# A change to a kernel

A Trainium2 kernel in raw Bass. Each change is traced through the code before it is run; then its result is given, and at the end why.

## The inputs

From the reference program:

~~~python
D_MODEL = 1024
BATCH = 1
SEQ = 1024
DEPTH = 2
DEC_BATCH = 8
DEC_SEQ = 16
PAST_LEN = 128
CHUNK = 64
Q_BLOCK = 128
N_MIXERS = 2
N_MLA = (DEPTH + 1) // 2
N_SB = DEPTH // 2
MLA_HEADS = 8
MLA_NOPE = 128
MLA_ROPE = 64
MLA_V = 128
MLA_Q_LORA = 512
MLA_KV_LORA = 256
MLA_IN = MLA_Q_LORA + MLA_KV_LORA + MLA_ROPE
ROPE_THETA = 10000.0
SB_HEADS = 16
SB_HEAD_DIM = 64
SB_WIDTH = SB_HEADS * SB_HEAD_DIM
D_FF = 4 * D_MODEL
EPS = 1e-6
kernel_name = 'hybrid_mla_stickbreaking_streaming_step'
_drawn_inputs = setup_inputs
def setup_inputs(seed: int = 0) -> dict:
    key = jax.random.key(seed)
    ks = jax.random.split(key, 24)
    f32 = jnp.float32
    def w(k, shape, fan_in):
        return jax.random.normal(k, shape, f32) * (fan_in ** -0.5)
    def gain(k, shape):
        return 1.0 + 0.1 * jax.random.normal(k, shape, f32)
    return {
        'x_prompt': jax.random.normal(ks[0], (BATCH, SEQ, D_MODEL), f32),
        'x_sample': jax.random.normal(ks[1], (DEC_BATCH, DEC_SEQ, D_MODEL), f32),
        'cache_mla_ckv': jax.random.normal(ks[2], (N_MLA, DEC_BATCH, PAST_LEN, MLA_KV_LORA), f32),
        'cache_mla_krope': jax.random.normal(ks[3], (N_MLA, DEC_BATCH, PAST_LEN, MLA_ROPE), f32),
        'cache_sb_k': jax.random.normal(ks[4], (N_SB, DEC_BATCH, PAST_LEN, SB_HEADS, SB_HEAD_DIM), f32),
        'cache_sb_v': jax.random.normal(ks[5], (N_SB, DEC_BATCH, PAST_LEN, SB_HEADS, SB_HEAD_DIM), f32),
        'norm_mix': gain(ks[6], (DEPTH, D_MODEL)),
        'norm_mlp': gain(ks[7], (DEPTH, D_MODEL)),
        'norm_final': gain(ks[8], (D_MODEL,)),
        'mla_w_in': w(ks[9], (N_MLA, D_MODEL, MLA_IN), D_MODEL),
        'mla_g_q': gain(ks[10], (N_MLA, MLA_Q_LORA)),
        'mla_w_qb': w(ks[11], (N_MLA, MLA_Q_LORA, MLA_HEADS * (MLA_NOPE + MLA_ROPE)), MLA_Q_LORA),
        'mla_g_kv': gain(ks[12], (N_MLA, MLA_KV_LORA)),
        'mla_w_kvb': w(ks[13], (N_MLA, MLA_KV_LORA, MLA_HEADS * (MLA_NOPE + MLA_V)), MLA_KV_LORA),
        'mla_w_o': w(ks[14], (N_MLA, MLA_HEADS * MLA_V, D_MODEL), MLA_HEADS * MLA_V),
        'sb_w_in': w(ks[15], (N_SB, D_MODEL, 3 * SB_WIDTH), D_MODEL),
        'sb_w_o': w(ks[16], (N_SB, SB_WIDTH, D_MODEL), SB_WIDTH),
        'mlp_w_up': w(ks[17], (DEPTH, D_MODEL, D_FF), D_MODEL),
        'mlp_w_down': w(ks[18], (DEPTH, D_FF, D_MODEL), D_FF),
    }
def setup_inputs(seed=0):
    import zlib
    import numpy as np
    out = dict(_drawn_inputs(seed))
    spreads = {}
    factors = {'mla_g_q': 3.319}
    for name, (base, spread) in spreads.items():
        noise = np.random.default_rng([zlib.crc32(name.encode()), seed]).standard_normal(out[name].shape)
        drawn = base * np.exp(spread * noise) if base else spread * noise
        out[name] = __import__('jax').numpy.asarray(drawn.astype(out[name].dtype))
    for name, factor in factors.items():
        out[name] = (out[name] * factor).astype(out[name].dtype)
    return out
~~~

## The kernel

This version passes the check below. Parts that the changes do not touch are left out, as marked.

~~~python
from contextlib import ExitStack
import numpy as np
import concourse.bass as bass
from concourse import mybir
F32 = mybir.dt.float32
F32R = mybir.dt.float32r
BF16 = mybir.dt.bfloat16
ACT = mybir.ActivationFunctionType
ALU = mybir.AluOpType
AX = mybir.AxisListType
P = 128
D_MODEL = 1024
KT = D_MODEL // P
SEQ = 1024
DEC_BATCH, DEC_SEQ, PAST = 8, 16, 128
NPT = SEQ // P
NT = NPT + 1
TOK = NT * P
HEADS, NOPE, ROPE, VDIM = 8, 128, 64, 128
Q_LORA, KV_LORA = 512, 256
QT, CT = Q_LORA // P, KV_LORA // P
MLA_IN = Q_LORA + KV_LORA + ROPE
SB_HEADS, SB_DIM = 16, 64
D_FF = 4 * D_MODEL
EPS = 1e-6
# ... lines 26 to 31 left out
GQ = 2 * P
def semaphores(nc, names):
    return {n: nc.alloc_semaphore(n) for n in names.split()}
def f32(ap):
    return ap.bitcast(F32)
def product(pe, out, w, m, start, stop):
    pe.matmul(out, w[0], m[0], start=start, stop=False)
    pe.matmul(out, w[0], m[1], start=False, stop=False)
    return pe.matmul(out, w[1], m[0], start=False, stop=stop)
def swap_halves(ap, heads):
    return ap.rearrange("p (h i c) -> p h i c", h=heads, i=2)[:, :, ::-1, :]
class Signal:
    def __init__(self, nc, name, credit=0):
        self.sem, self.credit = nc.alloc_semaphore(name), credit
    def start(self, engine):
        engine.sem_inc(self.sem, self.credit)
    def wait(self, engine, count):
        engine.wait_ge(self.sem, count + self.credit)
def mla_input_stage(nc, io, scratch):
    with nc.cleanup_on_exit(), ExitStack() as ctx:
        def sb(name, shape, dt=F32):
            return ctx.enter_context(nc.sbuf_tensor(name, shape, dt))
        x_in = [sb(f"a_x{u}", [P, D_MODEL]) for u in range(2)]
        square_junk = sb("a_junk", [P, D_MODEL])
        xn = sb("a_xn", [P, D_MODEL])
# ... lines 57 to 61 left out
        h_t = [[sb(f"a_h{u}{s}", [P, KT, P], F32R) for s in "hl"] for u in range(2)]
        w_in = sb("a_winh", [P, KT, MLA_IN], F32R)
# ... lines 64 to 67 left out
        w_in = [w_in, sb("a_winl", [P, KT, MLA_IN], F32R)]
# ... lines 69 to 80 left out
        rs = sb("a_rs", [P, NT, 3])
        half = sb("a_half", [P, 1])
        bank = ctx.enter_context(nc.psum_tensor("a_ps", [P, 8, 512], F32))
# ... lines 84 to 90 left out
        ident = io["ident"]
# ... lines 92 to 95 left out
        w_lo = [s["a_w_lo_pool"], s["a_w_lo_dve"]]
# ... lines 97 to 99 left out
        block = ctx.enter_context(nc.Block())
# ... lines 101 to 185 left out
            def weights_hi(n):
                act.wait_ge(w_arrived[n], 16)
                raw, hi, _ = pieces[n]
                act.copy(hi, raw).then_inc(s["a_w_hi"], 1)
# ... lines 190 to 230 left out
            def weights_rest(n):
                pool.wait_ge(s["a_w_hi"], n + 1)
                raw, hi, lo = pieces[n]
                pool.tensor_tensor(lo, raw, f32(hi), ALU.subtract).then_inc(w_lo[0], 1)
# ... lines 235 to 288 left out
            def weights_rest(n):
                dve.wait_ge(s["a_w_hi"], n + 1)
                raw, hi, lo = pieces[n]
                dve.tensor_tensor(lo, raw, f32(hi), ALU.subtract).then_inc(w_lo[1], 1)
# ... lines 293 to 406 left out
    first = P if keys == 640 else 0
    chunks, at = [], first
# ... lines 409 to 419 left out
STEPS = 2 * NPT
# ... lines 421 to 428 left out
        def sb(name, shape, dt=F32):
            return ctx.enter_context(nc.sbuf_tensor(name, shape, dt))
        wq_raw = sb("b_wq_raw", [P, QT, 2, NOPE])
        wkv_raw = sb("b_wkv_raw", [P, CT, 2, NOPE + VDIM])
        wq = [sb(f"b_wq{s}", [P, QT, 2, NOPE], F32R) for s in "hl"]
        wkv = [sb(f"b_wkv{s}", [P, CT, 2, NOPE + VDIM], F32R) for s in "hl"]
        qn = [sb(f"b_qn{s}", [P, 2, TOK], F32R) for s in "hl"]
        kn = [sb(f"b_kn{s}", [P, 2, SEQ], F32R) for s in "hl"]
        v = [sb(f"b_v{s}", [P, NPT, 2 * VDIM], F32R) for s in "hl"]
        qr = sb("b_qr", [P, 2, SEQ], F32R)
        prob = [sb(f"b_p{u}", [P, SEQ]) for u in range(3)]
        pt = [[sb(f"b_pt{u}{s}", [P, NPT, GQ], F32R) for s in "hl"] for u in range(2)]
        o_st = [sb(f"b_o{u}", [P, GQ]) for u in range(2)]
        stat = sb("b_stat", [P, STEPS, 4])
        bank = ctx.enter_context(nc.psum_tensor("b_ps", [P, 8, 512], F32))
        score = [bank[:, 2 * u:2 * u + 2, :].rearrange("p b c -> p (b c)") for u in range(2)]
        cqT, ckvT, krT, ident = io["cqT"], io["ckvT"], io["krT"], io["ident"]
        def signal(name, credit=0):
            return Signal(nc, name, credit)
        wq_in, wkv_in, qr_in = signal("b_wq_in"), signal("b_wkv_in"), signal("b_qr_in")
        w_hi, w_lo = signal("b_w_hi"), signal("b_w_lo")
# ... lines 450 to 455 left out
        recip, normed = signal("b_recip"), signal("b_normed")
# ... lines 457 to 466 left out
        block = ctx.enter_context(nc.Block())
# ... lines 468 to 490 left out
            def body(i, more_weights, more_pairs):
                for g in range(GROUPS - 1):
                    store(i, g)
                if more_weights:
                    w_lo.wait(sp, 2 * (i + 2))
                    load_weights(i + 2)
                if more_pairs:
                    s_done.wait(sp, STEPS * (i + 1))
                    load_rotary(i + 1)
                store(i, GROUPS - 1)
# ... lines 501 to 510 left out
            def weights_hi(i):
                wq_in.wait(act, 32 * (i + 1))
                act.copy(wq[0][:], wq_raw[:]).then_inc(w_hi.sem, 1)
                wkv_in.wait(act, 16 * (i + 1))
                act.copy(wkv[0][:], wkv_raw[:]).then_inc(w_hi.sem, 1)
# ... lines 516 to 578 left out
            def weights_lo(i):
                w_hi.wait(dve, 2 * i + 1)
                dve.tensor_tensor(wq[1][:], wq_raw[:], f32(wq[0][:]), ALU.subtract).then_inc(w_lo.sem, 1)
                w_hi.wait(dve, 2 * i + 2)
                dve.tensor_tensor(wkv[1][:], wkv_raw[:], f32(wkv[0][:]), ALU.subtract).then_inc(w_lo.sem, 1)
# ... lines 584 to 726 left out
def mla_sample_stage(nc, io, scratch):
    assert (PAST + DEC_SEQ - 1) // CHUNK <= PAST // CHUNK
    with nc.cleanup_on_exit(), ExitStack() as ctx:
        def sb(name, shape, dt=F32):
            return ctx.enter_context(nc.sbuf_tensor(name, shape, dt))
        def signal(name, credit=0):
            return Signal(nc, name, credit)
# ... lines 734 to 746 left out
        stat = sb("c_stat", [P, DEC_BATCH, 4])
        bank = ctx.enter_context(nc.psum_tensor("c_ps", [P, 8, 512], F32))
        q_smp, ckvT, krT, ident = io["q_smp"], io["ckvT"], io["krT"], io["ident"]
        SMP = slice(SEQ, TOK)
        w_in, cache_in, qr_loaded, qr_ready = (signal(f"c_{n}") for n in ("w", "cache", "qrl", "qrr"))
# ... lines 752 to 754 left out
        recip, normed, t_done, t_out = (signal(f"c_{n}") for n in ("rc", "nd", "t", "to"))
        pv_done, lat_out, o_done, o_out, stored = (signal(f"c_{n}") for n in ("pv", "lo", "o", "oo", "st"))
        block = ctx.enter_context(nc.Block())
        @block.sync
        def _(sp):
            sp.dma_start(w_kvb[:].rearrange("p k h c -> p k (h c)"),
                         io["mla_w_kvb"][0].rearrange("(k p) n -> p k n", p=P)).then_inc(w_in.sem, 16)
            sp.dma_start(qr_in[:], scratch["qr"][:, :, SMP].rearrange("h p c -> p h c")).then_inc(
                qr_loaded.sem, 16)
            for dst, src in ((cache_c[:], io["cache_mla_ckv"][0].rearrange("b s c -> s b c")),
                             (cache_r[:, :, 0, :], io["cache_mla_krope"][0].rearrange("b s c -> s b c")),
                             (cache_r[:, :, 1, :], io["cache_mla_krope"][0].rearrange("b s c -> s b c")),
                             (new_c[:], io["new_s_ckv"][0].rearrange("b s c -> s b c"))):
                sp.dma_start(dst, src).then_inc(cache_in.sem, 16)
            o_out.wait(sp, 2)
            sp.dma_start(scratch["oT"][:, :, SMP].rearrange("h p c -> p h c"), o_all[:]).then_inc(
                stored.sem, 16)
            stored.wait(sp, 16)
# ... lines 773 to 907 left out
class NormToFeatures:
    def __init__(self, nc, ctx, name, x, gain, xn, junk, h_t, bank, ident):
        self.x, self.gain, self.xn, self.junk, self.h_t, self.bank = x, gain, xn, junk, h_t, bank
        self.ident = ident
        self.stat = ctx.enter_context(nc.sbuf_tensor(f"{name}_stat", [P, NT, 3], F32))
        self.half = ctx.enter_context(nc.sbuf_tensor(f"{name}_half", [P, 1], F32))
        self.squared, self.mean, self.rs, self.normed, self.turned, self.hi, self.lo, self.half_set = (
            Signal(nc, f"{name}_{n}") for n in ("sq", "mean", "rs", "xn", "xt", "hi", "lo", "half"))
    def act_squares(self, act, t):
        if t >= 1:
            self.squared.wait(act, t)
        act.activation(self.junk[:], self.x[:, t, :], ACT.Square,
                       accum_out=self.stat[:, t, 0:1]).then_inc(self.squared.sem, 1)
    def pool_start(self, pool):
        pool.memset(self.half[:], -0.5).then_inc(self.half_set.sem, 1)
        self.half_set.wait(pool, 1)
    def pool_inverse_rms(self, pool, t):
        self.squared.wait(pool, t + 1)
        pool.tensor_scalar(self.stat[:, t, 1:2], self.stat[:, t, 0:1], 1.0 / D_MODEL, EPS,
                           ALU.mult, ALU.add).then_inc(self.mean.sem, 1)
# ... lines 928 to 936 stand in the diff
    def pe_transposes(self, pe, t):
        self.normed.wait(pe, t + 1)
        for b in range(2):
            if t >= 2:
                self.lo.wait(pe, 2 * (t - 2) + b + 1)
            for c in range(4):
                k = 4 * b + c
                last = pe.transpose(self.bank[:, 2 * (t % 2) + b, c * P:(c + 1) * P],
                                    self.xn[t % 2][:, k * P:(k + 1) * P], self.ident[:])
            last.then_inc(self.turned.sem, 1)
    def _bank(self, t, b):
        return self.bank[:, 2 * (t % 2) + b, :].rearrange("p (k c) -> p k c", k=4)
    def act_hi(self, act, t):
        for b in range(2):
            self.turned.wait(act, 2 * t + b + 1)
            act.copy(self.h_t[0][:, 4 * b:4 * b + 4, t * P:(t + 1) * P], self._bank(t, b)).then_inc(
                self.hi.sem, 1)
    def dve_lo(self, dve, t):
        for b in range(2):
# ... lines 956 to 962 stand in the diff
    HALVES = 2
    DOWN = NT * HALVES
    O_PIECES = ((0, 1), (1, 3), (3, 6), (6, 9))
    x = io["x"]
    with nc.cleanup_on_exit(), ExitStack() as ctx:
        name = f"m{layer}"
        def sb(n, shape, dt=F32, stack=ctx):
            return stack.enter_context(nc.sbuf_tensor(f"{name}_{n}", shape, dt))
        def signal(n, credit=0):
            return Signal(nc, f"{name}_{n}", credit)
        def split(n, shape, stack=ctx):
            hi = sb(f"{n}h", shape, F32R, stack)
# ... lines 975 to 987 stand in the diff
        w_up.append([sb(f"up1{s}", [P, KT, P], F32R) for s in "hl"])
        up_raw = sb("up_raw", [P, KT, P])
        dn_raw = sb("dn_raw", [P, D_MODEL])
        with ExitStack() as early:
            junk = sb("junk", [P, D_MODEL], BF16, early)
        relu = [sb(f"relu{u}", [P, GROUP]) for u in range(2)]
# ... lines 994 to 999 stand in the diff
        o_hi, o_lo = signal("ohi"), signal("olo")
        up_in, up_hi, up_lo = signal("upin"), signal("uphi"), signal("uplo", 1)
        dn_in, dn_hi, dn_lo = signal("dnin"), signal("dnhi"), signal("dnlo", 1)
# ... lines 1003 to 1008 stand in the diff
            def load_w_o(k):
                sp.dma_start(w_o_t[k][0][:], w_o[k * P:(k + 1) * P, :]).then_inc(w_in[k].sem, 16)
            def load_outputs(g):
                a, b = (t * P for t in O_PIECES[g])
                sp.dma_start(o_raw[:, :, a:b], scratch["oT"][:, :, a:b].rearrange(
# ... lines 1014 to 1016 left out
            for k in range(1, KT):
                load_w_o(k)
            load_outputs(1)
            if load_x:
                sp.dma_start(x[:, 0:NPT, :], io["x_prompt"][0].rearrange("(t p) d -> p t d", p=P)).then_inc(
                    x_in.sem, 16)
                sp.dma_start(x[:, NPT, :], io["x_sample"].rearrange("b s d -> (b s) d")).then_inc(x_in.sem, 16)
            sp.dma_start(gain[:], io["norm_mlp"][layer:layer + 1, :].broadcast_to([P, D_MODEL])).then_inc(
                gain_in.sem, 16)
            for g in range(2, len(O_PIECES)):
# ... lines 1027 to 1038 stand in the diff
            def output_hi(t):
                g = [a <= t < b for a, b in O_PIECES].index(True)
                cols = slice(t * P, (t + 1) * P)
                o_in[g].wait(act, 16)
                act.copy(h_t[0][:, :, cols], o_raw[:, :, cols]).then_inc(o_hi.sem, 1)
            for k in range(KT):
                w_in[k].wait(act, 16)
                act.copy(w_o_t[k][1][0][:], w_o_t[k][0][:]).then_inc(w_hi.sem, 1)
# ... lines 1047 to 1050 left out
            for t in range(NT + 1):
                if t < NT:
                    added.wait(act, HALVES * (t + 1))
                    norm.act_squares(act, t)
# ... lines 1055 to 1061 stand in the diff
                    act.copy(w_up[j % 2][0][:], up_raw[:]).then_inc(up_hi.sem, 1)
                up_split(0)
                up_split(1)
                for j in range(CH):
                    dn_in.wait(act, 16 * (CH * c + j + 1))
                    dn_done.wait(act, DOWN + DOWN * c)
                    act.copy(w_dn[j][0][:], dn_raw[:]).then_inc(dn_hi.sem, 1)
                    for g in range(3):
                        n = 3 * j + g
                        up_done.wait(act, 12 * c + n + 1)
                        sq_done.wait(act, 12 * c + n - 1)
                        act.activation(relu[n % 2][:], bank[:, (n + 2) % 4, 0:GROUP], ACT.Relu).then_inc(
                            relu_done.sem, 1)
                        relu_done.wait(act, 12 * c + n + 1)
                        act.activation(u_t[0][:, j, g * GROUP:(g + 1) * GROUP], relu[n % 2][:],
# ... lines 1077 to 1094 stand in the diff
                                       ALU.subtract).then_inc(up_lo.sem, 1)
                up_rest(0)
                up_rest(1)
                for j in range(CH):
                    dn_hi.wait(pool, CH * c + j + 1)
                    pool.tensor_tensor(w_dn[j][1][:], dn_raw[:], f32(w_dn[j][0][:]), ALU.subtract).then_inc(
# ... lines 1101 to 1106 stand in the diff
            u_lo.start(dve)
            sq_done.start(dve)
            def add(t, half, count):
                n = HALVES * t + half
                dn_done.wait(dve, count + n + 1)
                cols = slice(half * 512, (half + 1) * 512)
                dve.tensor_tensor(x[:, t, cols], bank[:, 4 + n % 3, :], x[:, t, cols], ALU.add).then_inc(
                    added.sem, 1)
            def output_lo(t):
                o_hi.wait(dve, t + 1)
                hi, lo = (h[:, :, t * P:(t + 1) * P] for h in h_t)
                dve.tensor_tensor(lo, o_raw[:, :, t * P:(t + 1) * P], f32(hi), ALU.subtract).then_inc(o_lo.sem, 1)
            output_lo(0)
            for k in range(1, KT, 2):
                w_hi.wait(dve, k + 1)
                raw, (hi, lo) = w_o_t[k]
                dve.tensor_tensor(lo[:], raw[:], f32(hi[:]), ALU.subtract).then_inc(w_lo[1].sem, 1)
            output_lo(1)
            output_lo(2)
            if load_x:
                x_in.wait(dve, 32)
            gain_in.wait(dve, 16)
            for t in range(NT + 2):
                if t < NT:
                    for half in range(HALVES):
                        add(t, half, 0)
                if t + 3 < NT:
                    output_lo(t + 3)
                if 1 <= t <= NT:
# ... lines 1136 to 1142 stand in the diff
                    relu_done.wait(dve, 12 * c + n + 1)
                    u_lo.wait(dve, 12 * c + n - 1)
                    dve.tensor_tensor(sq[n % 2][:], relu[n % 2][:], relu[n % 2][:], ALU.mult).then_inc(
                        sq_done.sem, 1)
                    u_hi.wait(dve, 12 * c + n + 1)
# ... lines 1148 to 1156 stand in the diff
            dn_done.start(pe)
            def down(t, half, w, weights, count, ready=None):
                n = HALVES * t + half
                added.wait(pe, count + n - 2)
                for j, d in enumerate(weights):
                    if ready:
                        ready(j)
                    last = product(pe, bank[:, 4 + n % 3, :], [u[:, j, t * P:(t + 1) * P] for u in w],
                                   [m[:, half * 512:(half + 1) * 512] for m in d], j == 0,
                                   j == len(weights) - 1)
                last.then_inc(dn_done.sem, 1)
            for t in range(NT):
                o_lo.wait(pe, t + 1)
                for half in range(HALVES):
                    down(t, half, h_t, [w for _, w in w_o_t], 0,
                         (lambda k: w_lo[k % 2].wait(pe, k // 2 + 1)) if t == half == 0 else None)
                if t >= 2:
# ... lines 1174 to 1180 stand in the diff
                    up_lo.wait(pe, CH * c + j + 1)
                    if j == 0:
                        norm.lo.wait(pe, 2 * (NT if g == 2 else NT - 1))
                    for k in range(KT):
                        last = product(pe, bank[:, (n + 2) % 4, 0:GROUP], [w[:, k, :] for w in w_up[j % 2]],
                                       [h[:, k, g * GROUP:(g + 1) * GROUP] for h in h_t], k == 0, k == KT - 1)
                    last.then_inc(up_done.sem, 1)
                dn_lo.wait(pe, CH * (c + 1))
                for t in range(NT):
# ... lines 1190 to 1228 stand in the diff
                    rows = scratch["q"]
                else:
                    rows = io[f"new_{'s' if t == NPT else 'p'}_sb_{'k' if kind == 1 else 'v'}"][0].rearrange(
# ... lines 1232 to 1319 stand in the diff
    STEPS = 2 * PAIR_STEPS
    PREPARE_TASKS = [(kind, a, 4 * half, 4) for kind in range(2) for a in range(2) for half in range(2)]
    PREPARE_TASKS[-1:] = [(1, 1, 4, 2), (1, 1, 6, 2)]
    PREPARE = len(PREPARE_TASKS)
# ... lines 1324 to 1336 left out
        pair, _, q = cls.where(n)
# ... lines 1338 to 1343 left out
    def before(cls, n, last=False):
        return sum(len(cls.tasks(m, last)) for m in range(n))
def sb_attention_stage(nc, io, scratch):
# ... lines 1347 to 1349 left out
    with nc.cleanup_on_exit(), ExitStack() as ctx:
        def sb(name, shape, dt=F32):
            return ctx.enter_context(nc.sbuf_tensor(name, shape, dt))
        def signal(name, credit=0):
            return Signal(nc, name, credit)
        raw = [sb(f"e_raw_{x}", [P, NPT, 2, 2, SB_DIM]) for x in "qk"]
        v_raw = sb("e_raw_v", [P, NPT, 2, SB_DIM])
        q_st = [sb(f"e_q{u}", [P, 2, SEQ], F32R) for u in range(2)]
        k_tt = [[sb(f"e_k{u}{s}", [P, 2, SEQ], F32R) for s in "hl"] for u in range(2)]
        v = [[sb(f"e_v{u}{s}", [P, NPT, 3 * SB_DIM], F32R) for s in "hl"] for u in range(2)]
# ... lines 1360 to 1362 left out
        pt = [[sb(f"e_pt{u}{s}", [P, NPT, GQ], F32R) for s in "hl"] for u in range(2)]
        o_st = [sb(f"e_o{u}", [P, GQ]) for u in range(2)]
        zero = sb("e_zero", [P, 1])
        bank = ctx.enter_context(nc.psum_tensor("e_ps", [P, 8, 512], F32))
# ... lines 1367 to 1378 left out
        def operand(pair, index):
# ... lines 1380 to 1384 left out
            hi, lo = (k[:, a, cols] for k in k_tt[pair])
# ... lines 1386 to 1390 left out
        block = ctx.enter_context(nc.Block())
        @block.sync
        def _(sp):
# ... lines 1394 to 1410 left out
            def body(i, last):
                for pair in range(2):
                    for g in range(4):
                        store(i, 4 * pair + g)
                        if g == 1 and not (last and pair == 0) and not (last and pair == 1):
                            v_lo.wait(sp, 2 * i + pair + 2)
                            load_values(2 * i + pair + 2)
                        if g == 2 and not last:
                            t_done.wait(sp, S.PREPARE + TASKS * i + S.before(
                                pair * S.PAIR_STEPS + S.PREPARE_AT[-1] + 1))
                            load_queries_keys(2 * i + pair + 2)
# ... lines 1422 to 1433 left out
        def _(act):
# ... lines 1435 to 1437 left out
            def weights(i, n, last=False):
                first, _, used = score_columns(S.where(n)[2])
# ... lines 1440 to 1446 left out
            def prepare_hi(pair, index, m):
                hi = operand(pair, index)[0]
# ... lines 1449 to 1477 left out
            def body(i, last):
                for n in range(S.STEPS):
                    m = n + S.OUTPUT_LAG
                    if not (last and m >= S.STEPS):
                        step(i, m, last)
                    if n % 4 == 3:
                        output(i, n // 4)
                    if not (last and m >= S.STEPS):
                        transposed_hi(i, m, last)
# ... lines 1487 to 1509 left out
            def body(i, last):
                for n in range(S.STEPS):
                    if not (last and n + S.AHEAD >= S.STEPS):
                        weigh(i, n + S.AHEAD)
# ... lines 1514 to 1555 left out
            def body(i, last):
                for n in range(S.STEPS):
                    if not (last and n + S.AHEAD >= S.STEPS):
                        scan(i, n + S.AHEAD)
                    pair, m = S.where(n)[0], n % S.PAIR_STEPS
                    if m == S.VALUES_AT and not (last and pair == 1):
                        values_lo(2 * i + pair + 1, 1 - pair)
                    transposed_lo(i, n, last)
# ... lines 1564 to 1629 left out
            def body(i, last):
                for n in range(S.STEPS):
                    step(i, n + S.VALUES_LAG, last)
                    if n % 2 == 1:
                        values(i, n // 2, last)
# ... lines 1635 to 1644 left out
def sb_sample_stage(nc, io, scratch):
    PAIRS = SB_HEADS // 2
    HALF = PAIRS // 2
    STEPS = 2 * DEC_BATCH
    ROWS = 2 * DEC_SEQ
    with nc.cleanup_on_exit(), ExitStack() as ctx:
        def sb(name, shape, dt=F32):
            return ctx.enter_context(nc.sbuf_tensor(name, shape, dt))
        def signal(name, credit=0):
            return Signal(nc, name, credit)
# ... lines 1655 to 1668 left out
        bank = ctx.enter_context(nc.psum_tensor("f_ps", [P, 8, 512], F32))
# ... lines 1670 to 1677 left out
        t_done, t_out, pv_done, o_out, stored = (signal(f"f_{n}") for n in ("t", "to", "pv", "oo", "st"))
        block = ctx.enter_context(nc.Block())
# ... lines 1680 to 1697 left out
        def _(pool):
            pool.memset(q_z[:, 0:DEC_BATCH // 2], 0.0).then_inc(zeroed.sem, 1)
        @block.scalar
        def _(act):
            zeroed.wait(act, 2)
            for j in range(2):
                qt_done.wait(act, j + 1)
                for c in range(HALF):
                    for a in range(2):
                        rows, at = slice(a * SB_DIM, (a + 1) * SB_DIM), (2 * c + a) * DEC_SEQ
# ... lines 1708 to 1739 left out
        def _(dve):
# ... lines 1741 to 1755 left out
            def output(n):
                b, half = n // 2, n % 2
                pv_done.wait(dve, n + 1)
                for a in range(2):
                    rows = slice(a * SB_DIM, (a + 1) * SB_DIM)
# ... lines 1761 to 1783 left out
        def _(pe):
            ident = io["ident"]
# ... lines 1786 to 1803 left out
            def scores(n):
                b, half = n // 2, n % 2
# ... lines 1806 to 1815 left out
            def transposes(n):
# ... lines 1817 to 1820 left out
                pe.transpose(bank[0:DEC_SEQ, 4 + n % 2, P:2 * P], take[n % 2][:, PAST:KEYS],
                             ident[:]).then_inc(t_done.sem, 1)
            def values(n):
                b, half = n // 2, n % 2
# ... lines 1825 to 1837 left out
            for n in range(STEPS):
# ... lines 1839 to 1842 left out
                transposes(n)
                if n == 0:
                    new_v_in.wait(pe, 16)
# ... lines 1846 to 1898 stand in the diff
            return ctx.enter_context(nc.sbuf_tensor(name, shape, dt))
        io["ident"] = sb("ident", [P, P])
        io["ident16"] = sb("ident16", [P, P], BF16)
        io["chunk_mask"] = sb("chunk_mask", [P, P], BF16)
        io["causal_mask"] = sb("causal_mask", [P, P + DEC_SEQ], BF16)
        scratch = {
            "qr": nc.dram_tensor("scratch_qr", (HEADS, P, TOK), F32, kind="Internal").ap(),
            "oT": nc.dram_tensor("scratch_oT", (KT, P, TOK), F32, kind="Internal").ap(),
        }
        scratch["q"] = nc.dram_tensor("scratch_q", (TOK, D_MODEL), F32, kind="Internal").ap()
        with ExitStack() as mla:
            io["cqT"] = [mla.enter_context(nc.sbuf_tensor(f"cqT{s}", [P, QT, TOK], F32R)) for s in "hl"]
            io["ckvT"] = [mla.enter_context(nc.sbuf_tensor(f"ckvT{s}", [P, CT, TOK], F32R)) for s in "hl"]
            io["krT"] = [mla.enter_context(nc.sbuf_tensor(f"krT{s}", [P, TOK], F32R)) for s in "hl"]
            mla_input_stage(nc, io, scratch)
            io["q_smp"] = mla.enter_context(nc.sbuf_tensor("q_smp", [P, HEADS, P], F32))
# ... lines 1915 to 1926 stand in the diff
_OUTS = [("y_prompt", (1, SEQ, D_MODEL)), ("y_sample", (DEC_BATCH, DEC_SEQ, D_MODEL)),
         ("new_p_ckv", (1, 1, SEQ, KV_LORA)), ("new_p_krope", (1, 1, SEQ, ROPE)),
         ("new_p_sb_k", (1, 1, SEQ, SB_HEADS, SB_DIM)), ("new_p_sb_v", (1, 1, SEQ, SB_HEADS, SB_DIM)),
# ... lines 1930 to 1932 left out
def shape_constants():
    half = ROPE // 2
    inv = (THETA ** (-np.arange(0, ROPE, 2) / ROPE)).astype(np.float32)
    pos = np.arange(TOK, dtype=np.float32)
# ... lines 1937 to 1939 left out
    def by_tile(a, b):
        both = np.concatenate([a, b], axis=1).reshape(NT, P, 2 * half)
# ... lines 1942 to 1955 left out
    arrays, io = {}, {}
# ... lines 1957 to 1961 left out
    for name, shape in _OUTS:
        io[name] = nc.dram_tensor(name, shape, F32, kind="ExternalOutput").ap()
# ... lines 1964 to 1966 left out
~~~

## The check

Each version is built for the chip and then run in the instruction-level simulator with its race detector on. The run must end, and the outputs must be finite and agree with the reference within bounds. A version can fail by a data race, a semaphore race, a deadlock, NaN or inf, wrong values, a read of memory that it has not written, or a refusal by the build. The simulator fills memory that was never written with NaN and refuses most reads of bytes that still belong to an earlier tile.

## Change 1, to the kernel above

~~~diff
--- before.py
+++ after.py
@@ -928,9 +928,11 @@
         self.mean.wait(pool, t + 1)
         pool.tensor_tensor(self.stat[:, t, 2:3], self.stat[:, t, 1:2], self.half[:],
                            ALU.pow).then_inc(self.rs.sem, 1)
-    def dve_scale(self, dve, t):
+    def dve_scale(self, dve, t, stored=None):
         self.rs.wait(dve, t + 1)
-        if t >= 2:
+        if t >= 2 and stored:
+            stored[t % 2].wait(dve, 16 * (t // 2))
+        elif t >= 2:
             self.turned.wait(dve, 2 * (t - 1))
         dve.scalar_tensor_tensor(out=self.xn[t % 2][:], in0=self.x[:, t, :], scalar=self.stat[:, t, 2:3],
                                  in1=self.gain[:], op0=ALU.mult, op1=ALU.mult).then_inc(self.normed.sem, 1)
@@ -956,7 +958,13 @@
             self.hi.wait(dve, 2 * t + b + 1)
             hi, lo = (h[:, 4 * b:4 * b + 4, t * P:(t + 1) * P] for h in self.h_t)
             dve.tensor_tensor(lo, self._bank(t, b), f32(hi), ALU.subtract).then_inc(self.lo.sem, 1)
-def output_and_mlp_stage(nc, io, scratch, layer, w_o, load_x):
+def tokens_split(nc, ctx, name):
+    hi = ctx.enter_context(nc.sbuf_tensor(f"{name}_h", [P, KT, TOK], F32R))
+    with nc.sbuf_tensor(f"{name}_raw", [P, KT, TOK], F32) as raw:
+        pass
+    return raw, (hi, ctx.enter_context(nc.sbuf_tensor(f"{name}_l", [P, KT, TOK], F32R)))
+def output_and_mlp_stage(nc, io, scratch, layer, w_o, load_x, tokens, next_gain):
+    final = layer == 1
     CH = 4
     CHUNKS = D_FF // (CH * P)
     GROUP = TOK // 3
@@ -975,13 +983,15 @@
             with ExitStack() as before:
                 raw = sb(f"{n}r", shape, F32, before)
             return raw, (hi, sb(f"{n}l", shape, F32R, stack))
-        o_raw, h_t = split("h", [P, KT, TOK])
+        o_raw, h_t = tokens
         w_o_t = [split(f"dn{u}", [P, D_MODEL]) for u in range(CH)]
         w_dn = [w for _, w in w_o_t]
         with ExitStack() as early:
             w_o_t += [split(f"wo{u}", [P, D_MODEL], early) for u in range(CH, KT)]
             gain = sb("gain", [P, D_MODEL], stack=early)
         u_t = [sb(f"u{s}", [P, CH, TOK], F32R) for s in "hl"]
+        with ExitStack() as late:
+            gain_2 = sb("gain2", [P, D_MODEL], stack=late)
         w_up = [[sb(f"up0{s}", [P, KT, P], F32R) for s in "hl"]]
         with ExitStack() as early:
             xn = [sb(f"xn{u}", [P, D_MODEL], stack=early) for u in range(2)]
@@ -994,6 +1004,8 @@
         sq = [sb(f"sq{u}", [P, GROUP]) for u in range(2)]
         bank = ctx.enter_context(nc.psum_tensor(f"{name}_ps", [P, 8, 512], F32))
         norm = NormToFeatures(nc, ctx, f"{name}n", x, gain, xn, junk, h_t, bank, io["ident"])
+        norm_2 = NormToFeatures(nc, ctx, f"{name}f", x, gain_2, xn, junk, h_t, bank, io["ident"])
+        y_out = [signal(f"yout{u}") for u in range(2)]
         x_in, gain_in = signal("x"), signal("gain")
         w_in, o_in = [signal(f"w{k}") for k in range(KT)], [signal(f"o{g}") for g in range(len(O_PIECES))]
         w_hi, w_lo = signal("whi"), [signal("wlo_pool"), signal("wlo_dve")]
@@ -1003,6 +1015,10 @@
         up_done, dn_done = signal("up", 4), signal("dn", 1)
         relu_done, sq_done, u_hi, u_lo = signal("relu", 4), signal("sq", 2), signal("uhi"), signal("ulo", 2)
         added = signal("add", 3)
+        def chunks(engine, body):
+            with engine.Fori(0, CHUNKS - 1) as c:
+                body(c, False)
+            body(CHUNKS - 1, True)
         block = ctx.enter_context(nc.Block())
         @block.sync
         def _(sp):
@@ -1027,12 +1043,25 @@
                 load_outputs(g)
             up_rows = io["mlp_w_up"][layer].rearrange("(k p) f -> p k f", p=P)
             down_rows = io["mlp_w_down"][layer].rearrange("(f p) d -> f p d", p=P)
-            with sp.Fori(0, CHUNKS) as c:
+            def body(c, last):
                 for j in range(CH):
                     up_lo.wait(sp, CH * c + j)
                     sp.dma_start(up_raw[:], up_rows[:, :, bass.ds((CH * c + j) * P, P)]).then_inc(up_in.sem, 16)
                     dn_lo.wait(sp, CH * c + j)
                     sp.dma_start(dn_raw[:], down_rows[CH * c + j]).then_inc(dn_in.sem, 16)
+                if not last:
+                    return
+                up_done.wait(sp, 12 * c + 9)
+                sp.dma_start(gain_2[:], next_gain.broadcast_to([P, D_MODEL])).then_inc(gain_in.sem, 16)
+                if final:
+                    for t in range(NT):
+                        norm_2.normed.wait(sp, t + 1)
+                        rows = io["y_prompt"][0, t * P:(t + 1) * P, :] if t < NPT else \
+                            io["y_sample"].rearrange("b s d -> (b s) d")
+                        sp.dma_start(rows, xn[t % 2][:]).then_inc(y_out[t % 2].sem, 16)
+                    for u in range(2):
+                        y_out[u].wait(sp, 16 * ((NT + 1 - u) // 2))
+            chunks(sp, body)
         @block.scalar
         def _(act):
             relu_done.start(act)
@@ -1055,7 +1084,7 @@
                 if t >= 1:
                     norm.act_hi(act, t - 1)
             norm.turned.wait(act, 2 * NT)
-            with act.Fori(0, CHUNKS) as c:
+            def body(c, last):
                 def up_split(j):
                     up_in.wait(act, 16 * (CH * c + j + 1))
                     up_done.wait(act, 3 * (CH * c + j) - 3)
@@ -1077,18 +1106,28 @@
                                        ACT.Square).then_inc(u_hi.sem, 1)
                     if j + 2 < CH:
                         up_split(j + 2)
+                if not last:
+                    return
+                for t in range(NT + 1):
+                    if t < NT:
+                        added.wait(act, DOWN + DOWN * c + HALVES * (t + 1))
+                        norm_2.act_squares(act, t)
+                    if t >= 1 and not final:
+                        norm_2.act_hi(act, t - 1)
+            chunks(act, body)
         @block.gpsimd
         def _(pool):
             up_lo.start(pool)
             dn_lo.start(pool)
             norm.pool_start(pool)
+            norm_2.pool_start(pool)
             for k in range(0, KT, 2):
                 w_hi.wait(pool, k + 1)
                 raw, (hi, lo) = w_o_t[k]
                 pool.tensor_tensor(lo[:], raw[:], f32(hi[:]), ALU.subtract).then_inc(w_lo[0].sem, 1)
             for t in range(NT):
                 norm.pool_inverse_rms(pool, t)
-            with pool.Fori(0, CHUNKS) as c:
+            def body(c, last):
                 def up_rest(j):
                     up_hi.wait(pool, CH * c + j + 1)
                     pool.tensor_tensor(w_up[j % 2][1][:], up_raw[:], f32(w_up[j % 2][0][:]),
@@ -1101,6 +1140,10 @@
                         dn_lo.sem, 1)
                     if j + 2 < CH:
                         up_rest(j + 2)
+                if last:
+                    for t in range(NT):
+                        norm_2.pool_inverse_rms(pool, t)
+            chunks(pool, body)
         @block.vector
         def _(dve):
             added.start(dve)
@@ -1136,7 +1179,7 @@
                     norm.dve_scale(dve, t - 1)
                 if t >= 2:
                     norm.dve_lo(dve, t - 2)
-            with dve.Fori(0, CHUNKS) as c:
+            def body(c, last):
                 for n in range(12):
                     j, g = n // 3, n % 3
                     cols = slice(g * GROUP, (g + 1) * GROUP)
@@ -1148,9 +1191,17 @@
                     sq_done.wait(dve, 12 * c + n + 1)
                     dve.tensor_tensor(u_t[1][:, j, cols], sq[n % 2][:], f32(u_t[0][:, j, cols]),
                                       ALU.subtract).then_inc(u_lo.sem, 1)
-                for t in range(NT):
-                    for half in range(HALVES):
-                        add(t, half, DOWN + DOWN * c)
+                if last:
+                    gain_in.wait(dve, 32)
+                for t in range(NT + 2 if last else NT):
+                    if t < NT:
+                        for half in range(HALVES):
+                            add(t, half, DOWN + DOWN * c)
+                    if last and 1 <= t <= NT:
+                        norm_2.dve_scale(dve, t - 1, y_out if final else None)
+                    if last and t >= 2 and not final:
+                        norm_2.dve_lo(dve, t - 2)
+            chunks(dve, body)
         @block.tensor
         def _(pe):
             up_done.start(pe)
@@ -1174,7 +1225,7 @@
                     norm.pe_transposes(pe, t - 2)
             norm.pe_transposes(pe, NT - 2)
             norm.pe_transposes(pe, NT - 1)
-            with pe.Fori(0, CHUNKS) as c:
+            def body(c, last):
                 for n in range(12):
                     j, g = n // 3, n % 3
                     relu_done.wait(pe, 12 * c + n - 3)
@@ -1190,39 +1241,45 @@
                     u_lo.wait(pe, 12 * c + 9 + t // 3 + 1)
                     for half in range(HALVES):
                         down(t, half, u_t, w_dn, DOWN + DOWN * c)
-def sb_input_stage(nc, io, scratch):
+                    if last and not final and t >= 2:
+                        if t == 2:
+                            relu_done.wait(pe, 12 * (c + 1))
+                        norm_2.pe_transposes(pe, t - 2)
+                if last and not final:
+                    norm_2.pe_transposes(pe, NT - 2)
+                    norm_2.pe_transposes(pe, NT - 1)
+            chunks(pe, body)
+def sb_input_stage(nc, io, scratch, h_t):
     WIDTH = 512
     GROUPS_W = 3 * D_MODEL // WIDTH
     PIECES = 4
-    x = io["x"]
     with nc.cleanup_on_exit(), ExitStack() as ctx:
         def sb(name, shape, dt=F32):
             return ctx.enter_context(nc.sbuf_tensor(name, shape, dt))
         def signal(name, credit=0):
             return Signal(nc, name, credit)
-        h_t = [sb(f"d_h{s}", [P, KT, TOK], F32R) for s in "hl"]
-        gain = sb("d_gain", [P, D_MODEL])
-        xn = [sb(f"d_xn{u}", [P, D_MODEL]) for u in range(2)]
-        junk = sb("d_junk", [P, D_MODEL], BF16)
-        w_raw = [sb(f"d_wraw{u}", [P, 2, WIDTH]) for u in range(2)]
-        w = [[sb(f"d_w{u}{s}", [P, 2, WIDTH], F32R) for s in "hl"] for u in range(2 * PIECES)]
+        w = []
+        for u in range(2 * PIECES):
+            hi = sb(f"d_w{u}h", [P, 2, WIDTH], F32R)
+            with nc.sbuf_tensor(f"d_w{u}raw", [P, 2, WIDTH], F32) as raw:
+                pass
+            w.append((raw, hi, sb(f"d_w{u}l", [P, 2, WIDTH], F32R)))
         stage = [sb(f"d_out{u}", [P, WIDTH]) for u in range(3)]
         bank = ctx.enter_context(nc.psum_tensor("d_ps", [P, 8, 512], F32))
-        norm = NormToFeatures(nc, ctx, "dn", x, gain, xn, junk, h_t, bank, io["ident"])
-        gain_in, w_in = signal("d_gain_in"), [signal(f"d_w_in{u}") for u in range(2)]
-        w_hi, w_lo = signal("d_w_hi"), signal("d_w_lo")
+        w_in = [signal(f"d_w_in{u}") for u in range(2 * PIECES)]
+        w_hi, w_lo = signal("d_w_hi"), [signal("d_wlo_dve"), signal("d_wlo_pool")]
         done, copied, stored = signal("d_done"), signal("d_copied"), [signal(f"d_st{u}") for u in range(3)]
         TASKS = GROUPS_W * NT
+        N = GROUPS_W * PIECES
         block = ctx.enter_context(nc.Block())
         @block.sync
         def _(sp):
-            sp.dma_start(gain[:], io["norm_mix"][1:2, :].broadcast_to([P, D_MODEL])).then_inc(gain_in.sem, 16)
             def load(n):
                 g, j = n // PIECES, n % PIECES
-                if n >= 2:
-                    w_lo.wait(sp, n - 1)
-                sp.dma_start(w_raw[n % 2][:], io["sb_w_in"][0].rearrange("(k p) n -> p k n", p=P)[
-                    :, 2 * j:2 * j + 2, g * WIDTH:(g + 1) * WIDTH]).then_inc(w_in[n % 2].sem, 16)
+                if g >= 2:
+                    done.wait(sp, NT * (g - 1))
+                sp.dma_start(w[n % (2 * PIECES)][0][:], io["sb_w_in"][0].rearrange("(k p) n -> p k n", p=P)[
+                    :, 2 * j:2 * j + 2, g * WIDTH:(g + 1) * WIDTH]).then_inc(w_in[n % (2 * PIECES)].sem, 16)
             def destination(g, t):
                 kind, cols = g // 2, slice((g % 2) * WIDTH, (g % 2 + 1) * WIDTH)
                 if kind == 0:
@@ -1232,88 +1289,58 @@
                         "b s h c -> (b s) (h c)")
                     t = 0 if t == NPT else t
                 return rows[t * P:(t + 1) * P, cols]
-            for n in range(PIECES + 2):
+            for n in range(2 * PIECES):
                 load(n)
             for n in range(TASKS):
                 copied.wait(sp, n + 1)
                 sp.dma_start(destination(n // NT, n % NT), stage[n % 3][:]).then_inc(stored[n % 3].sem, 16)
-                piece = (n // NT + 1) * PIECES + n % NT + 2
-                if n % NT < PIECES and piece < GROUPS_W * PIECES:
+                piece = (n // NT + 1) * PIECES + n % NT
+                if n % NT < PIECES and 2 * PIECES <= piece < N:
                     load(piece)
             for u in range(3):
                 stored[u].wait(sp, 16 * TASKS // 3)
         @block.scalar
         def _(act):
             def weights_hi(n):
-                w_in[n % 2].wait(act, 16 * (n // 2 + 1))
-                g = n // PIECES
-                if g >= 2:
-                    done.wait(act, NT * (g - 1))
-                act.copy(w[n % (2 * PIECES)][0][:], w_raw[n % 2][:]).then_inc(w_hi.sem, 1)
-            for t in range(2):
-                norm.act_squares(act, t)
-                weights_hi(2 * t)
-                weights_hi(2 * t + 1)
-            for t in range(2):
-                norm.act_squares(act, t + 2)
-                norm.act_hi(act, t)
+                w_in[n % (2 * PIECES)].wait(act, 16 * (n // (2 * PIECES) + 1))
+                raw, hi, _ = w[n % (2 * PIECES)]
+                act.copy(hi[:], raw[:]).then_inc(w_hi.sem, 1)
+            for n in range(PIECES):
+                weights_hi(n)
             for n in range(TASKS):
                 g, t = n // NT, n % NT
-                if t < PIECES and g + 1 < GROUPS_W:
-                    weights_hi((g + 1) * PIECES + t)
-                if n + 4 < NT:
-                    norm.act_squares(act, n + 4)
-                if n + 2 < NT:
-                    norm.act_hi(act, n + 2)
+                if t >= NT - PIECES and g + 1 < GROUPS_W:
+                    weights_hi((g + 1) * PIECES + t - (NT - PIECES))
                 done.wait(act, n + 1)
                 if n >= 3:
                     stored[n % 3].wait(act, 16 * (n // 3))
                 act.copy(stage[n % 3][:], bank[:, 4 + n % 4, :]).then_inc(copied.sem, 1)
+        def weights_rest(engine, n):
+            w_hi.wait(engine, n + 1)
+            raw, hi, lo = w[n % (2 * PIECES)]
+            engine.tensor_tensor(lo[:], raw[:], f32(hi[:]), ALU.subtract).then_inc(w_lo[n % 2].sem, 1)
         @block.gpsimd
         def _(pool):
-            norm.pool_start(pool)
-            def weights_lo(n):
-                w_hi.wait(pool, n + 1)
-                hi, lo = w[n % (2 * PIECES)]
-                pool.tensor_tensor(lo[:], w_raw[n % 2][:], f32(hi[:]), ALU.subtract).then_inc(w_lo.sem, 1)
-            for t in range(2):
-                norm.pool_inverse_rms(pool, t)
-                weights_lo(2 * t)
-                weights_lo(2 * t + 1)
-            for t in range(2, 4):
-                norm.pool_inverse_rms(pool, t)
-            for n in range(PIECES, GROUPS_W * PIECES):
-                if n == NT - 1:
-                    norm.pool_inverse_rms(pool, n)
-                weights_lo(n)
-                if n < NT - 1:
-                    norm.pool_inverse_rms(pool, n)
+            for n in range(1, N, 2):
+                weights_rest(pool, n)
         @block.vector
         def _(dve):
-            gain_in.wait(dve, 16)
-            for t in range(NT + 1):
-                if t < NT:
-                    norm.dve_scale(dve, t)
-                if t >= 1:
-                    norm.dve_lo(dve, t - 1)
+            for n in range(0, N, 2):
+                weights_rest(dve, n)
         @block.tensor
         def _(pe):
-            norm.pe_transposes(pe, 0)
-            norm.pe_transposes(pe, 1)
             for n in range(TASKS):
                 g, t = n // NT, n % NT
                 if n >= 4:
                     copied.wait(pe, n - 3)
-                if g == 0:
-                    norm.lo.wait(pe, 2 * (t + 1))
-                w_lo.wait(pe, PIECES * (g + 1))
                 for k in range(KT):
-                    piece = w[(g % 2) * PIECES + k // 2]
+                    if t == 0 and k % 2 == 0:
+                        piece = g * PIECES + k // 2
+                        w_lo[piece % 2].wait(pe, piece // 2 + 1)
+                    _, *piece = w[(g % 2) * PIECES + k // 2]
                     last = product(pe, bank[:, 4 + n % 4, :], [h[:, k, t * P:(t + 1) * P] for h in h_t],
                                    [m[:, k % 2, :] for m in piece], k == 0, k == KT - 1)
                 last.then_inc(done.sem, 1)
-                if g == 0 and t + 2 < NT:
-                    norm.pe_transposes(pe, t + 2)
 class SbSchedule:
     PAIRS = SB_HEADS // 2
     PAIR_STEPS = 2 * NPT
@@ -1846,53 +1873,6 @@
                 if n >= 1:
                     values(n - 1)
             values(STEPS - 1)
-def final_norm_stage(nc, io):
-    x = io["x"]
-    with nc.cleanup_on_exit(), ExitStack() as ctx:
-        def sb(name, shape, dt=F32):
-            return ctx.enter_context(nc.sbuf_tensor(name, shape, dt))
-        gain = sb("g_gain", [P, D_MODEL])
-        junk = sb("g_junk", [P, D_MODEL], BF16)
-        y = sb("g_y", [P, NT, D_MODEL])
-        stat = sb("g_stat", [P, NT, 3])
-        half = sb("g_half", [P, 1])
-        gain_in, squared, mean, rs, half_set, y_done, stored = (
-            Signal(nc, f"g_{n}") for n in ("gain_in", "sq", "mean", "rs", "half_set", "yd", "st"))
-        block = ctx.enter_context(nc.Block())
-        @block.sync
-        def _(sp):
-            sp.dma_start(gain[:], io["norm_final"].rearrange("(o d) -> o d", o=1).broadcast_to(
-                [P, D_MODEL])).then_inc(gain_in.sem, 16)
-            for t in range(NT):
-                y_done.wait(sp, t + 1)
-                rows = io["y_prompt"][0, t * P:(t + 1) * P, :] if t < NPT else \
-                    io["y_sample"].rearrange("b s d -> (b s) d")
-                sp.dma_start(rows, y[:, t, :]).then_inc(stored.sem, 16)
-            stored.wait(sp, 16 * NT)
-        @block.scalar
-        def _(act):
-            for t in range(NT):
-                if t >= 1:
-                    squared.wait(act, t)
-                act.activation(junk[:], x[:, t, :], ACT.Square, accum_out=stat[:, t, 0:1]).then_inc(
-                    squared.sem, 1)
-        @block.gpsimd
-        def _(pool):
-            pool.memset(half[:], -0.5).then_inc(half_set.sem, 1)
-            half_set.wait(pool, 1)
-            for t in range(NT):
-                squared.wait(pool, t + 1)
-                pool.tensor_scalar(stat[:, t, 1:2], stat[:, t, 0:1], 1.0 / D_MODEL, EPS,
-                                   ALU.mult, ALU.add).then_inc(mean.sem, 1)
-                mean.wait(pool, t + 1)
-                pool.tensor_tensor(stat[:, t, 2:3], stat[:, t, 1:2], half[:], ALU.pow).then_inc(rs.sem, 1)
-        @block.vector
-        def _(dve):
-            gain_in.wait(dve, 16)
-            for t in range(NT):
-                rs.wait(dve, t + 1)
-                dve.scalar_tensor_tensor(out=y[:, t, :], in0=x[:, t, :], scalar=stat[:, t, 2:3],
-                                         in1=gain[:], op0=ALU.mult, op1=ALU.mult).then_inc(y_done.sem, 1)
 def build(nc, io):
     with ExitStack() as ctx:
         def sb(name, shape, dt=F32):
@@ -1915,12 +1895,15 @@
             mla_attention_stage(nc, io, scratch)
             mla_sample_stage(nc, io, scratch)
         io["x"] = sb("x", [P, NT, D_MODEL])
-        output_and_mlp_stage(nc, io, scratch, 0, io["mla_w_o"][0], True)
-        sb_input_stage(nc, io, scratch)
+        with ExitStack() as first:
+            tokens = tokens_split(nc, first, "h0")
+            output_and_mlp_stage(nc, io, scratch, 0, io["mla_w_o"][0], True, tokens, io["norm_mix"][1:2, :])
+            sb_input_stage(nc, io, scratch, tokens[1])
         sb_attention_stage(nc, io, scratch)
         sb_sample_stage(nc, io, scratch)
-        output_and_mlp_stage(nc, io, scratch, 1, io["sb_w_o"][0], False)
-        final_norm_stage(nc, io)
+        tokens = tokens_split(nc, ctx, "h1")
+        output_and_mlp_stage(nc, io, scratch, 1, io["sb_w_o"][0], False, tokens,
+                             io["norm_final"].rearrange("(o d) -> o d", o=1))
 _INS = ["x_prompt", "x_sample", "cache_mla_ckv", "cache_mla_krope", "cache_sb_k", "cache_sb_v",
         "norm_mix", "norm_mlp", "norm_final", "mla_w_in", "mla_g_q", "mla_w_qb", "mla_g_kv",
         "mla_w_kvb", "mla_w_o", "sb_w_in", "sb_w_o", "mlp_w_up", "mlp_w_down"]
~~~

### Trace

1. The diff, hunk by hunk.
- `dve_scale` gains `stored`; it may wait on a store semaphore instead of `turned`.
- `tokens_split` allocates hi, a freed raw, then lo.
- The MLP stage takes `tokens`, overlays `gain_2` on `w_up[0]`, and adds `norm_2` and `y_out`.
- `chunks` peels chunk 7 on every engine.
- sp, act, pool, dve and pe get a tail that runs `norm_2`, using banks 0-3, `xn`, `junk`, `h_t`, `x`.
- `sb_input_stage` loses its norm, takes `h_t`, overlays raw on lo in 8 slots, and splits `w_lo` over two engines.
- `final_norm_stage` goes; `build` passes tokens and gains.

2. `dve_scale`. With `y_out`, t=2 waits `y_out[0]` at 16 (store of tile 0); t=3 waits `y_out[1]` at 16; t=8 waits `y_out[0]` at 64 (tiles 0, 2, 4, 6). Each store signals `y_out[t % 2]`, so xn is not overwritten during a store. The closing sp waits are 16*5 and 16*4: nine stores. Other calls fall to `elif` as before.

3. Overlays. `gain_2` is 4096 bytes, freed, then `up0h` (8*128*4 = 4096) takes that place. Could the gain DMA hit weights still in use? sp waits `up_done` at 12c+9: matmul n=8, the last with j=2, hence the last reader of `w_up[0]`. Act's copy and the pool's read come earlier through `up_hi`, `up_lo`, PE. Chunk 7 has no later `up_split` of slot 0. Closed by `up_done.wait(sp, 12 * c + 9)`.
`gain_in` is raised to 16 before that and waited by dve early, which the second DMA follows through `up_done`; 32 cannot be met by anything but both.

4. `xn` overlays `up1h` and `up1l`. PE issues up n=0..11, then `down`. The skill page on the Tensor engine states that matmuls complete in program order, and dve's `add(0, ...)` waits `dn_done`, before `dve_scale(0)`. Thus the j=3 reads of slot 1 are over. The pool's read of `up1h` ended before `up_lo`, which PE waited on.

5. `junk` (2048 bytes) lies on relu0 (1536) and part of relu1. Does act's first square of `norm_2` overwrite relu data still being read? act waits `added` for two adds of chunk 7. Dve issued them after n=11, where it waited `u_hi` (act's read of relu done) and `sq_done` (its own read done). Both readers are therefore finished.

6. Counts. `added` for act is 18+126+2(t+1); dve's adds in the peeled body use count 144, the same base. With c an int of 7, `bass.ds` and `down_rows[...]` receive ints. `norm_2` has its own semaphores, stat and half; `pool_start` writes half and waits `half_set` before any pow. Names `m0f_...` and `m0n_...` do not clash.

7. PSUM. Transposes write banks 2*(t%2)+b, 0 to 3, which up results share. The `relu_done.wait(pe, 12 * (c + 1))` at t==2 precedes the first transpose, so act's reads of all twelve results are complete. `down` uses banks 4 to 6. From transpose tile 2 on, `self.lo.wait` orders the bank against act and dve: dve_lo itself follows `hi`. No bank is open in an accumulation group. The PSUM skill page's warning about one bank used by two engines at once is met by those waits.

8. `h_t` is rewritten by `act_hi` and `dve_lo`. Readers were the up matmuls; all twelve precede the transposes in PE order, and `turned` comes after. Closed.

9. Could the tail deadlock? Follow t=5, layer 0. PE: `down(5)` waits adds numbered up to 2*5+1-2=9, meaning tile 4's first half, then transposes(3) needing normed 4. Dve iteration 4 does add(4) and `dve_scale(3)`, needing rs 4 from act square 3. Act does square 3 after `act_hi(1)`, needing transposes(1), which PE did at t=3. `dve_scale(3)` also needs turned 4, transposes 0 and 1. `dve_lo(2)` at dve iteration 4 needs transposes(2), PE at t=4 after `down(4)`, which needs only adds through 7. Ending: PE does transposes 7, 8; dve iterations 9, 10 do scale 8 and lo 7, 8; act iteration 9 does hi 8. No cycle. In layer 1, scale waits on stores instead of `turned`, and sp issues them in tile order.

10. Gain order: stage 0 gets `norm_mix[1:2]`, stage 1 `norm_final` as (1, 1024); both broadcast to [128, 1024]. Right gains.

11. Input stage, space and waits. Raw and lo share one 4096-byte slot. Piece 8 (group 2) waits `done` at 9, when all tasks of group 0, the slot's last readers, are done. Act's new hi follows `w_in`, hence that wait. Pieces in act's order: 0-3, then t=5..8 give 4, 5, 6, 7 in g=0, up to 23 in g=4; `w_hi` counts match n+1. Even pieces go to dve and odd to pool; PE waits `w_lo[piece % 2]` at piece//2+1, e.g. piece 23: `w_lo[1]` at 12, the pool's twelfth. Groups 0 and 1 are loaded before the tasks; from g=1 to 4, sp loads group g+1 at t=0..3 of group g, before act asks at t=5. `w_in` wait for piece 8 is 32 on slot 0: correct.
The in-place subtraction has exactly equal input and output addresses, so no shifted overlap of the kind the VectorE skill page warns of.
`_, *piece` leaves [hi, lo], unpacked by the product.

12. Who writes `h_t` in that stage? Layer 0's `norm_2`, columns 0 to 1151, all nine tiles, before its Block ends. The removed `norm.lo.wait` is replaced by that stage end.

13. Space in the MLP stage, bytes per partition: x 36864, h 73728, dn 32768, u 36864 (equal to the early wo plus gain, 36864), up 16384, raws 8192, relu and sq 6144: 210944. Ident and masks add 512+256+256+288, giving 212256. Two norms add 2*112, or 320 if padded to 32: 212576, below the limit of about 212,800. It fits by about 250 bytes on the printed allocations. Input stage: 36864+73728+65536+6144, well below.

14. Weighing: no fault was met. The riskiest access is the `gain_2` DMA over `up0h`, closed by the `up_done` wait at 12c+9; next is the space margin, which depends on the exact limit. The forecast is a pass.

Verdict before the run: it passes the check (chance of passing: 86 in 100).

### Result

The version deadlocked.

~~~text
DeadlockException: Deadlock detected!
simulate(): machine quiescent with 24 timeline(s) still parked — deadlock:
  core 0 I-17590: parked on SemWait { wait: SyncWait { sync_type: semaphore, id: 142, ant_name: Some("m0_dnlo"), wait_mode: sem_ge_reg, wait_value: None, wait_reg: Some("SP_tmp_4904") }, receive_overhead_ns: 0 }
  core 0 I-5101: parked on SemWait { wait: SyncWait { sync_type: semaphore, id: 144, ant_name: Some("m0_dn"), wait_mode: sem_ge_reg, wait_value: None, wait_reg: Some("Activation_tmp_5098") }, receive_overhead_ns: 8 }
  core 0 I-5443: parked on SemWait { wait: SyncWait { sync_type: semaphore, id: 141, ant_name: Some("m0_dnhi"), wait_mode: sem_ge_reg, wait_value: None, wait_reg: Some("Pool_tmp_5434") }, receive_overhead_ns: 35 }
  core 0 I-5782: parked on SemWait { wait: SyncWait { sync_type: semaphore, id: 144, ant_name: Some("m0_dn"), wait_mode: sem_ge_reg, wait_value: None, wait_reg: Some("DVE_tmp_5779") }, receive_overhead_ns: 7 }
  core 0 I-7029: parked on SemWait { wait: SyncWait { sync_type: semaphore, id: 111, ant_name: Some("m0f_xn"), wait_mode: sem_ge_imm, wait_value: Some(1), wait_reg: None }, receive_overhead_ns: 29 }
[cut]
~~~

## Trying a fix

The PE is the engine parked on `m0f_xn` at the immediate 1: `pe_transposes(pe, 0)` of `norm_2`. The other four printed lines (SP `m0_dnlo`, Activation `m0_dn`, Pool `m0_dnhi`, DVE `m0_dn`) wait on register values, so those engines are still inside `Fori`. Change 1 made the loop body `def body(c, last)`, but its up part assigns `last = product(...)`. From there `last` is an instruction, which is true, so `if last and not final and t >= 2` also emits the tail in looped chunks. In chunk 0, after `down` of tile 2, the PE waits for a scale that DVE issues only in chunk 7. DVE's `add(3, 0, ...)` needs the next `dn_done`; Activation, Pool and SP likely stall in chunk 1. The parameter must survive: renaming the local product result supplies that. No other changed `body` rebinds `last`; `down` has its own scope. The message is cut after these lines.

~~~diff
--- before.py
+++ after.py
@@ -1234,7 +1234,7 @@
                         norm.lo.wait(pe, 2 * (NT if g == 2 else NT - 1))
                     for k in range(KT):
-                        last = product(pe, bank[:, (n + 2) % 4, 0:GROUP], [w[:, k, :] for w in w_up[j % 2]],
+                        done = product(pe, bank[:, (n + 2) % 4, 0:GROUP], [w[:, k, :] for w in w_up[j % 2]],
                                        [h[:, k, g * GROUP:(g + 1) * GROUP] for h in h_t], k == 0, k == KT - 1)
-                    last.then_inc(up_done.sem, 1)
+                    done.then_inc(up_done.sem, 1)
                 dn_lo.wait(pe, CH * (c + 1))
                 for t in range(NT):
~~~

With `last` left as passed, the seven looped chunks emit no transposes on the PE and chunk 7 emits nine tiles of them, which matches the tails of Activation, Pool and DVE. No count, tensor or semaphore changes, and the local name `done` clashes with nothing printed in that body. The remaining risk is a fault first reached in the tail, in the overlaid input stage or in layer 1; recounting those waits shows none. Chance of passing: 90 in 100.

The patched version passed the check.

The run confirms that renaming the product result removes the deadlock and that no later fault fails the check; the patched version was not run on a chip. The patch cures the fault: `last` keeps the flag, so the loop emits no tail. It adds no wait and gives up neither an overlap nor a part of the change. Renaming the parameter and its tests in the tensor engine's `body` would also mend it.

## Why change 1 failed

The rule comes from Python, in the printed code: a parameter that is assigned inside its function holds the new value afterwards, so every later test of it reads that value. Before the change nothing tested the name in that loop.

On a chip the wait would be unsatisfiable too, a hang cause that the Trainium skill's "Debugging Trainium Hangs" names (not run).

The trace in hindsight. Step 9 went wrong: it asked "Could the tail deadlock?" and followed t=5 as if the tail ran only in the peeled chunk. What step 7 says of `relu_done.wait(pe, 12 * (c + 1))` is true, but it too passed over the test that stands above that wait. Step 14's "no fault was met" followed from this. Neither step 7 nor step 9 asked what `last` holds at `if last and not final and t >= 2:`. The unchanged line `last = product(pe, bank[:, (n + 2) % 4, 0:GROUP], ...)` stands in the same body, above that test, and shows it. Assumed without checking was that the parameter still holds the flag.

Layer 1 is spared by `not final`. The byte sum of step 13 and the wait counts of steps 2, 6 and 11 recount correctly. The patched version passed with those places unchanged, so no second fault showed.

To carry over. When a loop body becomes a function with a flag parameter, search that body for an older assignment to the same name, and evaluate each test of the flag after it for the looped call as well as the peeled one.
